# A change to a kernel

A Trainium2 kernel in raw Bass. Each change is traced through the code before it is run; then its result is given, and at the end why.

## The inputs

From the reference program:

~~~python
D_MODEL = 2048
BATCH = 1
SEQ = 256
DEPTH = 2
MIX = D_MODEL
D_MLA = MIX // 2
D_CONV = MIX - D_MLA
N_HEADS = 8
NOPE_DIM = 128
ROPE_DIM = 64
V_DIM = D_MLA // N_HEADS
QK_DIM = NOPE_DIM + ROPE_DIM
Q_LORA = 512
KV_LORA = 256
ROPE_THETA = 10000.0
Q_BLOCK = 128
CONV_K = 31
IN_COLS = Q_LORA + KV_LORA + ROPE_DIM + D_MLA + 2 * D_CONV + D_CONV
EPS = 1e-6
DEPTH_2 = 1
GRID_W = 64
D_MIX = D_MODEL
NH_A = 4
DH_A = D_MIX // 2 // NH_A
W_A = NH_A * DH_A
NH_B = 8
DH_B = (D_MIX - W_A) // NH_B
W_B = NH_B * DH_B
CHUNK = 64
WIN_ROWS_MAX = 8
WIN_COLS = 16
D_FF = ((8 * D_MODEL // 3 + 255) // 256) * 256
CONV_W = 3
N_MOD = 6
N_GATES = 4 * NH_A
IN_SIZES = (W_A, W_A, W_A, W_A, N_GATES, W_B, W_B, W_B)
IN_COLS_2 = sum(IN_SIZES)
IN_SPLITS = tuple(int(s) for s in np.cumsum(IN_SIZES)[:-1])
_drawn_inputs = setup_inputs
def setup_inputs(seed=0):
    out = dict(first_inputs(seed))
    for name, value in second_inputs(seed + 1).items():
        if name != "x":
            out[name + "_2"] = value
    return out
def setup_inputs(seed=0):
    import zlib
    import numpy as np
    out = dict(_drawn_inputs(seed))
    spreads = {}
    factors = {'ada_b': 2.794,
     'q_lat_g': 8.0,
     'kv_lat_g': 3.987,
     'q_norm_g': 8.0,
     'k_norm_g': 8.0,
     'glu_b': 8.0,
     'dw_b': 5.653,
     'conv_ln_g': 3.042,
     'conv_ln_b': 8.0,
     'b_pw': 5.612,
     'g_norm1_2': 8.0,
     'g_head_a_2': 45.2,
     'rpb_2': 8.0,
     'g_norm2_2': 8.0,
     'conv_b_2': 23.698,
     'g_final_2': 8.595}
    for name, (base, spread) in spreads.items():
        noise = np.random.default_rng([zlib.crc32(name.encode()), seed]).standard_normal(out[name].shape)
        drawn = base * np.exp(spread * noise) if base else spread * noise
        out[name] = __import__('jax').numpy.asarray(drawn.astype(out[name].dtype))
    for name, factor in factors.items():
        out[name] = (out[name] * factor).astype(out[name].dtype)
    return out
~~~

## The kernel

This version passes the check below. Parts that the changes do not touch are left out, as marked.

~~~python
from contextlib import ExitStack
import math
import concourse.bass as bass
from concourse import mybir
F32 = mybir.dt.float32
F32R = mybir.dt.float32r
I32 = mybir.dt.int32
ALU = mybir.AluOpType
ACT = mybir.ActivationFunctionType
AX_X = mybir.AxisListType.X
P = 128
T = 256
TT = T // P
# ... lines 14 to 16 left out
NH = 8
# ... lines 18 to 20 left out
DC = 1024
CT = DC // P
TAPS = 31
NHA, DHA = 4, 256
DFF = 5632
FT = DFF // P
GRID = 64
ROWS = T // GRID
WIN_ROWS, WIN_COLS = 8, 16
EPS = 1e-6
FAR = -1e30
CB = 256
UK = 4
UNIT = UK * CB
WB = 512
# ... lines 36 to 60 left out
KQ = KT // QUARTERS
# ... lines 62 to 66 left out
SUM_COLS = 16
# ... lines 68 to 78 left out
    def __init__(self, name, weights, blocks, cols, units, body, kind, hi, lo, col, ada=None, early=False, last_early=False,
                 by_pool=False):
        self.name, self.weights, self.blocks, self.cols = name, weights, blocks, cols
# ... lines 82 to 84 left out
        self.col, self.ada = col, ada
# ... lines 86 to 92 left out
def program(nc, a, out):
    ctx = ExitStack()
    base = -(-nc.sbuf_base // 32) * 32
    with ctx:
        def at(name, kb, shape, dt=F32):
            return nc.alloc_sbuf_tensor_at(name, shape, dt, offset=base + int(kb * 1024))
        def sem(name):
            return ctx.enter_context(nc.semaphore(name))
        def bank(name):
            return ctx.enter_context(nc.psum_tensor(name, [P, 512], F32))
# ... lines 103 to 115 left out
        ident = at("ident", 112, [P, P])
        ones_and_halves = at("ones_and_halves", 112.5, [P, P + CB2])
        ones, halves_of = ones_and_halves[:, 0:P], ones_and_halves[:, P:P + CB2]
# ... lines 119 to 155 left out
        u_pad = at("u_pad", W1 + 16, [P, CT, UW])
# ... lines 157 to 162 left out
        W2 = W1 + 16 + CT * UW * 4 / 1024
        lat = at("lat", W2, [P, 6, T])
        lat_sq = at("lat_sq", W1, [P, 6, T])
        dw_rows = at("dw_rows", W2, [TAPS, LAYERS, DC])
# ... lines 167 to 172 left out
        ln_sq = at("ln_sq", W2 + 12, [P, CT, T])
        sig = at("sig", W2 + 24, [P, 2, T])
        conv = at("conv", W2 + 24, [P, CT, T])
# ... lines 176 to 179 left out
        B1 = W0 + 28
        lower = at("lower", W0 + 26, [P, TT, T])
        scr2 = at("scr2", B1, [P, KT, T])
        qaT = at("qaT", B1, [P, CT, T])
        qbT = at("qbT", B1 + 8, [P, NH, T])
        kbT = at("kbT", B1 + 16, [P, NH, T])
        vb_tok = at("vb_tok", B1 + 24, [P, TT, DC])
        bias = at("bias", B1 + 32, [P, 2, NH, ROWS, GRID])
        logit2 = at("logit2", B1 + 48, [P, HEADS_AHEAD, TT, T])
        probT2 = at("probT2", B1 + 56, [P, 2, TT, T])
# ... lines 190 to 212 stand in the diff
        decay = at("decay", 97, [P, 2, TT, T])
        h_tok = at("h_tok", 101, [P, TT, DHA])
        wts = at("wts", 103, [P, 2, TT, T])
        h_part = at("h_part", 107, [P, TT, DHA])
        h_norm = at("h_norm", 109, [P, TT, DHA])
        G_hi = at("G_hi", W0, [P, FT, T], F32R)
        G_lo = at("G_lo", W0 + 44, [P, FT, T], F32R)
        glu = at("glu", 116, [P, 2, T])
        x_rows = at("x_rows", 80, [P, TT, DM])
        y_rows = at("y_rows", 64, [P, TT, DM])
# ... lines 223 to 237 stand in the diff
        ada_loaded = [sem(f"ada_loaded{s}") for s in range(FSLOTS)]
        w_hi_done = sem("w_hi_done")
        w_split = sem("w_split")
        w_used = sem("w_used")
# ... lines 242 to 258 left out
        stat_ready = sem("stat_ready")
        stat_read = sem("stat_read")
# ... lines 261 to 301 left out
        pad_stored = sem("pad_stored")
        bias_loaded = sem("bias_loaded")
        bias_masked = sem("bias_masked")
# ... lines 305 to 316 stand in the diff
        head_scale = sem("head_scale")
        head_normed = sem("head_normed")
        head_turned = sem("head_turned")
        hA_ready = sem("hA_ready")
        glu_out = sem("glu_out")
        G_hi_done = sem("G_hi_done")
# ... lines 323 to 329 stand in the diff
        rows_loaded = sem("rows_loaded")
        x_done = sem("x_done")
        row_squared = sem("row_squared")
# ... lines 333 to 347 left out
        def plain(start):
            return lambda i, k, B: start + (i * B + k) * CB
        O_ROPE, O_GATE = QLORA + KVLORA, QLORA + KVLORA + ROPE
        O_U, O_CG = O_GATE + DC, O_GATE + 3 * DC
        G = {}
        for l in range(LAYERS):
            wi = a["w_in"][l]
            if l == 0:
                first = G["first"] = product("first", wi, QUARTERS, CB, full, QUARTERS, "a", h_hi, h_lo, plain(0))
            else:
                G["lat", l] = product("lat", wi, 3, CB, full, 3, "a", h_hi, h_lo, plain(0), ada=(2 + 3 * l, 0, 1))
                G["krope", l] = product("krope", wi, 1, ROPE, full, 1, "s", h_hi, h_lo, plain(O_ROPE), ada=(2 + 3 * l, 12, 1))
            G["ua", l] = product("ua", wi, 4, CB, full, 4, "a", h_hi, h_lo,
                                 lambda i, k, B: O_U + (i * (B // 2) + k // 2) * CB + (1 - k % 2) * DC, ada=(2, 0, 1) if l == 0 else (2 + 3 * l, 16, 1))
            G["ub", l] = product("ub", wi, 4, CB, full, 2, "a", h_hi, h_lo,
                                 lambda i, k, B: O_U + 2 * CB + i * CB + (1 - k) * DC, ada=(2, 16, 1) if l == 0 else (3 + 3 * l, 0, 1))
            G["gate", l] = product("gate", wi, 4, CB, full, 4, "a", h_hi, h_lo, plain(O_GATE), by_pool=True)
            G["cgate", l] = product("cgate", wi, 4, CB, full, 4, "a", h_hi, h_lo, plain(O_CG), by_pool=True)
# ... lines 366 to 385 left out
        G["va"] = product("va", w2, 4, CB, full, 2, "b", h_hi, h_lo, plain(O_VA), ada=(9, 16, 1))
        G["oa"] = product("oa", w2, 4, CB, full, 4, "a", h_hi, h_lo, plain(O_OA), ada=(10, 0, 1))
        G["out2b"] = product("out2b", a["w_out_2"][0, DC:2 * DC], 8, CB, full[0:2], 8, "a", qb_hi, qb_lo, plain(0),
                             ada=(10, 16, 1))
        G["out2a"] = product("out2a", a["w_out_2"][0, 0:DC], 8, CB, full[0:2], 4, "a", hA_hi, hA_lo,
                             plain(0), last_early=True)
        G["upa"] = product("upa", a["w_up_2"][0], 2 * UP_FIRST, CB, full, 2, "a", h_hi, h_lo,
                           lambda i, k, B: i * CB + (1 - k) * DFF, ada=(11, 0, 0.5), early=True)
        G["upb"] = product("upb", a["w_up_2"][0], FT - 2 * UP_FIRST, CB, full, 2, "a", h_hi, h_lo,
                           lambda i, k, B: UP_FIRST * CB + i * CB + (1 - k) * DFF, early=True)
# ... lines 396 to 408 left out
        after = {id(g): n for g, n in zip(prods, prods[1:] + [None])}
# ... lines 410 to 417 left out
        uses = ["norm0", "first1", "first3"]
        for l in range(LAYERS):
            if l:
# ... lines 421 to 428 stand in the diff
        ROOT = {n: i for i, n in enumerate(TURNED)}
        def stat_write(pe, use):
            if USE[use]:
                pe.wait_ge(stat_read, USE[use])
        def stat_wait(e, use):
# ... lines 434 to 439 stand in the diff
                                                  "conv_ln_g", "conv_ln_b", "b_pw")])
        par_sources.append([a["b_ada_2"][0], a["g_norm1_2"][0]])
        par_sources.append([a["g_head_a_2"][0], a["g_norm2_2"][0], a["g_final_2"], a["conv_b_2"][0], a["conv_w_2"][0, 0]])
# ... lines 443 to 465 left out
        def first_sums(qt):
            return (bankO, stat)[qt % 2]
        def first_cols(b):
            return (b * CB, CB) if b < 3 else (O_ROPE, ROPE)
# ... lines 470 to 549 left out
        def _(sp):
# ... lines 551 to 561 left out
            def load_first(qt):
                for b, (k0, nk) in enumerate([(KQ * qt, KQ)] * 4):
# ... lines 564 to 566 left out
                    c, cols = first_cols(b)
# ... lines 568 to 606 left out
        def _(pool):
            steps = [0]
            def link(ins):
                steps[0] += 1
                ins.then_inc(pool_step, 1)
                pool.wait_ge(pool_step, steps[0])
            pool.memset(ident[:], 0.0).then_inc(ident_zero, 1)
            pool.wait_ge(ident_zero, 1)
            pool.affine_select(out=ident[:], in_=ident[:], compare_op=ALU.not_equal, fill=1.0, base=0,
                               pattern=[[-1, P]], channel_multiplier=1).then_inc(ident_done, 1)
            pool.memset(eps_t[:], EPS)
            pool.memset(ones[:], 1.0).then_inc(ones_done, 1)
            link(pool.memset(causal[:], 0.0))
            for t in range(TT):
                ins = pool.affine_select(out=causal[:, t, :], in_=causal[:, t, :], compare_op=ALU.is_ge,
                                         fill=FAR, base=P * t, pattern=[[-1, T]], channel_multiplier=1)
# ... lines 623 to 645 left out
            for t in range(TT):
                ins = pool.affine_select(out=lower[:, t, :], in_=lower[:, t, :], compare_op=ALU.is_ge,
                                         fill=FAR, base=-P * t, pattern=[[1, T]], channel_multiplier=-1)
# ... lines 649 to 657 left out
            for r in range(ROWS):
                g0 = GRID * (r % 2)
                for h in range(NH):
                    src = bass.AP(rpb_pad.tensor, (h * (2 * WIN_ROWS - 1) + WIN_ROWS - 1 - r) * PAD,
# ... lines 662 to 666 left out
            for g0 in range(0, P, GRID):
                left = every[g0:g0 + GRID, :, 0:outer]
                link(pool.affine_select(out=left, in_=left, compare_op=ALU.is_ge, fill=FAR,
                                        base=near - (GRID - 1), pattern=[[0, nv], [1, outer]],
                                        channel_multiplier=1))
                right = every[g0:g0 + GRID, :, WIN_COLS:GRID]
                ins = pool.affine_select(out=right, in_=right, compare_op=ALU.is_ge, fill=FAR,
                                        base=(GRID - 1) + near - 1 - WIN_COLS,
# ... lines 675 to 686 stand in the diff
            pool.dma_start(gate_dram.rearrange("(m p) -> p m", p=P), mod[:, 11, :],
                           allow_slow_non_contiguous=True).then_inc(gate_stored, 16)
            pool.wait_ge(gate_stored, 16)
            wait_out(pool, G["upb"])
            pool.dma_start(gate_row[:], gate_dram.partition_broadcast(P)).then_inc(rows_loaded, 16)
            pool.dma_start(final_row[:], a["g_final_2"].partition_broadcast(P)).then_inc(rows_loaded, 16)
        @block.scalar
        def _(act):
            steps = [0]
            def link(ins):
                steps[0] += 1
                ins.then_inc(act_step, 1)
                act.wait_ge(act_step, steps[0])
            for n, v in enumerate((a["c"], a["c_2"])):
                act.dma_start(c_raw[:, n, :], v[0].rearrange("(k j) -> k j", j=AU).unsqueeze(1).to_broadcast(
# ... lines 702 to 705 left out
            for s, vs in enumerate(par_sources):
# ... lines 707 to 716 left out
            act.activation(c16[:], c16_raw[:].unsqueeze(2).to_broadcast([P, FROWS, SUM_COLS]), ACT.Silu).then_inc(c16_done, 1)
            act.dma_start(inv_freq[:], a["inv_freq"].partition_broadcast(P)).then_inc(rope_loaded, 16)
            act.dma_start(pos_i[:], a["positions"][0].rearrange("(t p) -> p t", p=P),
                          allow_slow_non_contiguous=True).then_inc(rope_loaded, 16)
            for x in par_dmas[2:PAR_EARLY]:
                par_load(*x, const_loaded)
            def late_consts(part):
# ... lines 724 to 727 left out
                for l in range(LAYERS):
                    act.dma_start(dw_rows[:, l, :], a["dw_w"][l]).then_inc(const_loaded, 16)
                    for s, v in enumerate((a["q_norm_g"], a["k_norm_g"])):
                        act.dma_start(g_qk[:, l, s, :], v[l, NOPE:QK].partition_broadcast(P)).then_inc(const_loaded, 16)
            def tr_copy(n, dst, gain=1.0):
# ... lines 733 to 739 left out
                act.activation(dst, src, ACT.Copy, scale=gain).then_inc(tr_read, 1)
            def prep(g, i, k, before=None, beside=None, done=None, only=None):
                for u, (k0, nk) in enumerate(g.units):
# ... lines 743 to 747 left out
                    if not g.native:
# ... lines 749 to 752 left out
                        act.activation(w_hi[:, fixed % PARTS, 0:sz], w_raw[:, fixed % RAW, 0:sz],
                                       ACT.Copy).then_inc(w_hi_done, 1)
# ... lines 755 to 759 left out
            def halves(g, dst, func, bias_of=None, view=lambda x: x, beside=None):
                def finish(i, k):
                    wait_full(act, g, i, k)
                    for q in range(2):
                        kw = {} if bias_of is None else {"bias": bias_of(i, k, q)}
                        freed(act.activation(dst(i, k, q), view(half(g, k, q)), func, **kw), g, k)
                ahead(act, g, prep, finish, beside)
            def narrow(g, dst):
                def finish(i, k):
                    wait_full(act, g, i, k)
                    for q in range(2):
                        cols = slice(q * P, (q + 1) * P)
                        freed(act.activation(dst[:, cols], half(g, k, 0)[:, cols], ACT.Copy), g, k)
                ahead(act, g, prep, finish)
            def norm_root(r, buf):
# ... lines 775 to 780 left out
                stat_wait(act, f"norm{r}")
                dst, src = (root[:, 0:TT], stat[:, 0:TT]) if r else (rstd[:, 0, :], stat[:, 0:T])
                act.activation(dst, src, ACT.Sqrt, scale=1.0 / DM, bias=eps_t[:]).then_inc(stat_read, 1)
# ... lines 784 to 804 left out
            def attention(at_, lg, pt):
                def stage(_, s):
# ... lines 807 to 816 left out
                    if 0 <= h < NH:
                        n = NH * at_ + h
                        act.wait_ge(pt_ready, n + 1)
                        act.activation(pt[:, n % 2], bankT[:].rearrange("p (t q) -> p t q", t=TT),
                                       ACT.Copy).then_inc(pt_out, 1)
                return stage
            def split_hi(src, hi):
                act.activation(hi, src, ACT.Copy).then_inc(mix_hi_done, 1)
# ... lines 825 to 827 left out
            def par_copies():
                act.wait_ge(tr_ready, PAR_TR + 1)
                act.activation(par[:, par_first:PB], tr_ring(PAR_TR)[:, par_first:PB], ACT.Copy).then_inc(tr_read, 1)
                tr_copy(PAR_TR + 1, par[:, PB:PB + 220])
                tr_copy(PAR_TR + 2, dwT[:].rearrange("p l c k -> p (l c k)"))
            def first_high(qt, b):
# ... lines 834 to 838 left out
                act.activation(w_hi[:, fixed % PARTS, 0:sz], w_raw[:, fixed % RAW, 0:sz], ACT.Copy).then_inc(w_hi_done, 1)
            def first_out(b):
                wait_full(act, first, 0, b)
                for q in range(2):
                    if b < 3:
                        freed(act.activation(lat[:, 2 * b + q, :], half(first, b, q), ACT.Copy), first, b)
                    else:
                        cols = slice(q * P, (q + 1) * P)
# ... lines 847 to 863 left out
            for l in range(LAYERS):
# ... lines 865 to 885 left out
                def latent_root(_, v, l=l):
                    if v == ROOT_STEP:
                        stat_wait(act, f"lat{l}")
# ... lines 889 to 891 left out
                        ins.then_inc(stat_read, 1)
# ... lines 893 to 909 left out
                act.wait_ge(stat_read, USE[f"mean{l}"] + 1)
# ... lines 911 to 914 left out
                def channel_norm(_, n, l=l, p0=p0):
                    if n == VAR_STEP + 1:
                        stat_wait(act, f"var{l}")
                        act.activation(rstd[:, 0, :], stat[:, 0:T], ACT.Sqrt, scale=1.0 / DC,
                                       bias=eps_t[:]).then_inc(stat_read, 1)
# ... lines 920 to 928 left out
                act.activation(k_tok[:, :, :, NOPE:QK], krope[:].unsqueeze(2).to_broadcast([P, TT, NH, ROPE]),
                               ACT.Copy).then_inc(k_rope_out, 1)
# ... lines 931 to 950 left out
                for t in range(TT):
                    for h in range(NH):
                        ins = act.activation(k_tok[:, t, h, :], k_tok[:, t, h, :], ACT.Copy,
                                             scale=ss[:, 0, t * NH + h:t * NH + h + 1])
# ... lines 955 to 962 left out
                def attend_and_split(_, s, l=l, attend=attend):
                    attend(0, s)
                    if s >= STAGES:
                        act.wait_ge(o_read, NH * (l + 1))
                        j = 4 * (s - STAGES)
                        if j < CT:
# ... lines 969 to 974 left out
            halves(G["qb"], lambda i, k, q: flip(tile_of(qbT, i, k, q, 2))[:, :, ::-1], ACT.Copy, view=flip)
            halves(G["kb"], lambda i, k, q: tile_of(kbT, i, k, q, 2), ACT.Copy)
            halves(G["vb"], lambda i, k, q: vb_tok[:, q, bass.ds(i * (2 * CB) + k * CB, CB)], ACT.Copy)
            attend = attention(2, logit2, probT2)
            halves(G["qa"], lambda i, k, q: tile_of(qaT, i, k, q, 4), ACT.Copy, beside=attend)
            act.wait_ge(o_read, NH * 3)
            narrow(G["mg"], g_T)
            def gate_inputs(_, s):
# ... lines 983 to 986 left out
                for d in range(2):
                    act.activation(i_row[:, d, :], bankT[0:NHA, d * T:(d + 1) * T], ACT.Identity,
                                   bias=g_bias[:, 2 * d:2 * d + 1])
                    ins = act.activation(f_row[:, d, :], bankS[0:NHA, d * T:(d + 1) * T], ACT.Identity,
                                         bias=g_bias[:, 2 * d + 1:2 * d + 2])
                link(ins)
                link(act.activation(l_row[:], f_row[:], ACT.Abs))
# ... lines 994 to 1000 stand in the diff
                    j = 4 * QB_STEPS.index(s)
                    split_hi(qbT[:, j:j + 4, :], qb_hi[:, j:j + 4, :])
            halves(G["oa"], lambda i, k, q: tile_of(oaT, i, k, q, 4), ACT.Sigmoid, beside=queries_high)
            def head_decay(n, h):
                d = n % 2
                act.wait_ge(decay_in, n + 1)
                for t in range(TT):
                    ins = act.activation(decay[:, d, t, :], decay[:, d, t, :], ACT.Exp, bias=a_col[:, d, t, h:h + 1])
                ins.then_inc(decay_done, 1)
# ... lines 1010 to 1016 stand in the diff
                act.wait_ge(num_read, h + 1)
                for t in range(TT):
                    ins = act.activation(h_part[:, t, :], h_tok[:, t, :], ACT.Square, accum_out=hss[:, t:t + 1])
                link(ins)
                act.activation(hss[:], hss[:], ACT.Sqrt, scale=1.0 / DHA, bias=eps_t[:]).then_inc(head_rooted, 1)
            def head_norm(h):
# ... lines 1023 to 1025 left out
                for t in range(TT):
                    ins = act.activation(h_norm[:, t, :], h_tok[:, t, :], ACT.Copy, scale=hroot[:, t:t + 1])
                ins.then_inc(head_normed, 1)
            def head_high(h):
                act.wait_ge(hA_ready, h + 1)
# ... lines 1031 to 1041 stand in the diff
                        head_part(h - 1)
                    if h < NHA:
                        head_decay(2 * h, h)
                        head_decay(2 * h + 1, h)
# ... lines 1046 to 1057 left out
            def glu_act(i, k, g, i0):
                for q in range(2):
                    if k == 0:
                        wait_read(act, g, i, 0, q)
                        act.activation(glu[:, q, :], glu[:, q, :], ACT.Gelu,
                                       bias=par[:, bass.ds(i * 2 + 2 * i0 + PB + 40 + q, 1)]).then_inc(glu_out, 1)
                    else:
                        wait_read(act, g, i, 1, q)
                        act.activation(tile_of(G_hi, i, 0, q, 1, 2 * i0), glu[:, q, :], ACT.Copy).then_inc(G_hi_done, 1)
# ... lines 1067 to 1072 left out
            def row_squares(i, k):
                for t in range(TT):
                    act.wait_ge(x_done, TT * k + t + 1)
                    cols = slice(k * WB, (k + 1) * WB)
# ... lines 1077 to 1080 left out
            act.activation(rsums[:, 0, :], sums[:, 0, :], ACT.Sqrt, scale=1.0 / DM, bias=eps_t[:]).then_inc(row_root, 1)
            act.wait_ge(row_scale, 1)
            for t in range(TT):
                act.activation(y_rows[:, t, 0:DM - WB], y_rows[:, t, 0:DM - WB], ACT.Copy,
                               scale=negmax[:, 0, t:t + 1]).then_inc(y_scaled, 1)
        @block.vector
        def _(dve):
            steps = [0]
            def link(ins):
                steps[0] += 1
                ins.then_inc(dve_step, 1)
                dve.wait_ge(dve_step, steps[0])
# ... lines 1093 to 1102 left out
            def mod_out(n):
                stat_wait(dve, f"mod{n}")
                b = groups[n][2]
                ins = dve.tensor_tensor(by_half(mod[:, n, :]), summed_halves(stat), by_half(par[:, b:b + KT]), ALU.add)
                ins.then_inc(stat_read, 1)
                dve.wait_ge(stat_read, USE[f"mod{n}"] + 1)
# ... lines 1109 to 1128 left out
            def first_tiles(qt, between):
# ... lines 1130 to 1133 left out
                cols = slice(KQ * qt, KQ * (qt + 1))
                sums_ = first_sums(qt)[:, 0:2 * KQ * SUM_COLS].rearrange("p (g t c) -> p g t c", g=2, c=SUM_COLS)[:, :, :, 0]
# ... lines 1136 to 1139 left out
                else:
                    stat_wait(dve, f"first{qt}")
                dve.tensor_tensor(mod[:, 0:2, cols], sums_, bias_, ALU.add).then_inc(done, 1)
# ... lines 1143 to 1186 left out
            def norm_root(r):
                dve.wait_ge(stat_read, USE[f"norm{r}"] + 1)
# ... lines 1189 to 1280 left out
            dve.reduce_sum(halves_of, ident[:].rearrange("p (k c) -> p c k", c=CB2), AX_X).then_inc(halves_done, 1)
# ... lines 1282 to 1316 left out
            for l in range(LAYERS):
# ... lines 1318 to 1338 left out
                def latent_inverse(_, v, l=l):
                    if v == ROOT_STEP + 1:
                        dve.wait_ge(stat_read, USE[f"lat{l}"] + 1)
# ... lines 1342 to 1350 left out
                def convolve(steps, l=l, p0=p0):
                    for n in steps:
                        pair, k = divmod(n, TAPS)
                        for c in range(2):
# ... lines 1355 to 1360 left out
                            else:
                                dve.wait_ge(conv_tap, CT * TAPS * l + 2 * (n - 1) + c + 1)
# ... lines 1363 to 1373 left out
                stat_wait(dve, f"mean{l}")
                dve.wait_ge(conv_tap, CT * TAPS * (l + 1))
                mean = stat[:, 0:T].unsqueeze(1).to_broadcast([P, CT, T])
                dve.scalar_tensor_tensor(out=conv[:], in0=mean, scalar=-1.0 / DC, in1=conv[:], op0=ALU.mult,
                                         op1=ALU.add).then_inc(stat_read, 1)
# ... lines 1379 to 1391 left out
                def k_rotate(l=l):
# ... lines 1393 to 1395 left out
                    dve.tensor_tensor(ss[:, 0, :].rearrange("p (t h) -> p t h", t=TT),
                                      ss[:, 0, :].rearrange("p (t h) -> p t h", t=TT),
                                      ss_rope[:].unsqueeze(2).to_broadcast([P, TT, NH]), ALU.add).then_inc(qk_ss, 1)
# ... lines 1399 to 1411 left out
                def channel_norm(_, n, l=l):
                    if n == VAR_STEP + 2:
                        dve.wait_ge(stat_read, USE[f"var{l}"] + 1)
                        link(dve.reciprocal(rstd[:, 0, :], rstd[:, 0, :]))
                        for c in (0, 4):
                            dve.tensor_tensor(conv[:, c:c + 4, :], conv[:, c:c + 4, :],
                                              rstd[:, 0:1, :].to_broadcast([P, 4, T]), ALU.mult).then_inc(ln_scaled, 1)
# ... lines 1419 to 1441 left out
                def attend_and_split(_, s, attend=attend):
                    attend(0, s)
                    j = 4 * (s - STAGES - 1)
                    if 0 <= j < CT:
# ... lines 1446 to 1463 left out
                    mod_out(8)
            through(G["qa"], none, attend_and_sum)
            way = [lambda r: r, lambda r: r[:, ::-1]]
# ... lines 1467 to 1473 stand in the diff
                    ins = dve.tensor_tensor_scan(way[d](b_row[:, d, :]), one_row[:], way[d](f_row[:, d, :]), 0.0,
                                                 ALU.mult, ALU.add)
                link(ins)
                link(dve.tensor_tensor(i_row[:], i_row[:], b_row[:], ALU.subtract))
                for d in range(2):
                    ins = dve.tensor_tensor_scan(way[d](m_row[:, d, 0, :]), one_row[:], way[d](i_row[:, d, :]), -3e38,
                                                 ALU.mult, ALU.max)
                link(ins)
                link(dve.tensor_tensor(m_row[:, :, 1, :], m_row[:, :, 0, :], b_row[:], ALU.add))
# ... lines 1483 to 1490 stand in the diff
                dve.wait_ge(decay_done, n + 1)
                dve.wait_ge(scores_done, 2 * TT * (n // 2 + 1))
# ... lines 1493 to 1509 stand in the diff
            def head_scaled(h):
                dve.wait_ge(head_rooted, h + 1)
                dve.reciprocal(hroot[:], hss[:]).then_inc(head_scale, 1)
            def head_gate(h):
                dve.wait_ge(head_turned, h + 1)
                for j in range(2):
                    c = 2 * h + j
                    ins = dve.scalar_tensor_tensor(out=hA[:, c, :], in0=turn_bank[:, j * T:(j + 1) * T],
                                                   scalar=par[:, PB + c:PB + c + 1], in1=oaT[:, c, :],
# ... lines 1519 to 1584 left out
            def gain_rows(k):
                cols = slice(k * WB, (k + 1) * WB)
                for t in range(TT):
                    dve.wait_ge(row_squared, TT * k + t + 1)
                    dve.tensor_tensor(y_rows[:, t, cols], x_rows[:, t, cols], final_row[:, cols], ALU.mult).then_inc(row_gained, 1)
            def row_residual(i, k, g=G["down"]):
                cols = slice(k * WB, (k + 1) * WB)
# ... lines 1592 to 1597 left out
                for t in range(TT):
                    freed(dve.tensor_tensor(gated[:], half(g, k, t), gate_row[:, cols], ALU.mult), g, k)
                    wait_read(dve, g, i, k, t)
                    dve.tensor_tensor(x_rows[:, t, cols], x_rows[:, t, cols], gated[:], ALU.add).then_inc(x_done, 1)
# ... lines 1602 to 1615 left out
        def _(pe):
# ... lines 1617 to 1656 left out
            def summed(use, tiles, cols=T):
# ... lines 1658 to 1660 left out
                last.then_inc(stat_ready, 1)
            def reduce_mod(n):
# ... lines 1663 to 1670 left out
                last.then_inc(stat_ready, 1)
            def norm_first(buf):
# ... lines 1673 to 1676 left out
                last.then_inc(stat_ready, 1)
# ... lines 1678 to 1687 left out
            def norm(r):
# ... lines 1689 to 1704 left out
                last.then_inc(stat_ready, 1)
# ... lines 1706 to 1774 left out
            pe.transpose(dst[:, 0:par_first], par_rows[0:par_first, 0, :], ident[0:par_first, 0:par_first]).then_inc(tr_ready, 1)
            def first_reduce(qt):
# ... lines 1777 to 1781 left out
                last.then_inc((first_summed, stat_ready)[qt % 2], 1)
            def first_unit(qt, b):
                n, fixed = first.unit(0, qt, b)
                cols = first_cols(b)[1]
# ... lines 1786 to 1836 left out
            for l in range(LAYERS):
# ... lines 1838 to 1842 left out
                def latent_sums(_, n, l=l):
# ... lines 1844 to 1846 left out
                    if n in (LATENT_STEP, LATENT_STEP + 1):
                        for j in range(3 * (n - LATENT_STEP), 3 * (n - LATENT_STEP) + 3):
                            last = token_sums(0 if j < 4 else TT, lat_sq[:, j, :], j == 0, j in (3, 5))
                        if n == LATENT_STEP + 1:
                            last.then_inc(stat_ready, 1)
# ... lines 1852 to 1864 left out
                def mean(pair, l=l):
                    if pair == 0:
                        stat_write(pe, f"mean{l}")
                    pe.wait_ge(conv_tap, CT * TAPS * l + 2 * TAPS * (pair + 1))
                    for c in (2 * pair, 2 * pair + 1):
                        last = pe.matmul(stat[:, 0:T], ones[:], conv[:, c, :], start=(c == 0), stop=(c == CT - 1))
                    if pair == CT // 2 - 1:
                        last.then_inc(stat_ready, 1)
# ... lines 1873 to 1929 left out
            def gate_inputs(_, s):
# ... lines 1931 to 1934 left out
                for kind, dst in enumerate((bankT, bankS)):
                    for d in range(2):
                        c = 2 * NHA * d + NHA * kind
                        last = pe.matmul(dst[0:NHA, d * T:(d + 1) * T], ident[0:4 * NHA, c:c + NHA], g_T[:],
                                         start=True, stop=True)
                last.then_inc(rows_ready, 1)
            multiply(G["ka"], gate_inputs)
            multiply(G["va"])
# ... lines 1943 to 1983 stand in the diff
                        pe.wait_ge(hA_ready, h - 1)
                    for j in range(2):
                        for t in range(TT):
                            last = pe.transpose(turn_bank[:, j * T + t * P:j * T + (t + 1) * P],
                                                h_norm[:, t, j * P:(j + 1) * P], ident[:])
# ... lines 1989 to 1996 left out
            def rows_out(_, v):
                b = v - len(G["down"].units) - ROWS_FIRST
                if 0 <= b < 8:
                    dst = tr_bank(Y_TR + b)
                    for j in range(4):
                        kt = 4 * (b % 4) + j
                        last = pe.transpose(dst[:, j * P:(j + 1) * P], xT[:, kt, (b // 4) * P:(b // 4 + 1) * P], ident[:])
# ... lines 2004 to 2009 left out
def kernel(**inputs):
# ... lines 2011 to 2016 left out
    a = {n[3:]: nc.dram_tensor(n, v.shape, mybir.dt.from_np(v.dtype), kind="ExternalInput").ap()
# ... lines 2018 to 2022 left out
~~~

## The check

Each version is built for the chip and then run in the instruction-level simulator with its race detector on. The run must end, and the outputs must be finite and agree with the reference within bounds. A version can fail by a data race, a semaphore race, a deadlock, NaN or inf, wrong values, a read of memory that it has not written, or a refusal by the build. The simulator fills memory that was never written with NaN and refuses most reads of bytes that still belong to an earlier tile.

## Change 1, to the kernel above

~~~diff
--- before.py
+++ after.py
@@ -190,23 +190,23 @@
         zrow = at("zrow", B1 + 60, [P, P])
         hA = at("hA", 80, [P, CT, T])
         kaT = at("kaT", B1 + 24, [P, CT, T])
-        va_tok = at("va_tok", B1 + 32, [P, TT, DC])
-        oaT = at("oaT", B1 + 40, [P, CT, T])
+        va_tok = at("va_tok", B1 + 32, [P, TT, NHA, DHA + 1])
+        oaT = at("oaT", B1 + 40 + 32 / 1024, [P, CT, T])
         hA_hi = at("hA_hi", B1 + 24, [P, CT, T], F32R)
         hA_lo = at("hA_lo", 80, [P, CT, T], F32R)
         qb_hi = at("qb_hi", B1 + 16, [P, NH, T], F32R)
         qb_lo = at("qb_lo", B1 + 8, [P, NH, T], F32R)
-        g_T = at("g_T", B1 + 40, [4 * NHA, T])
-        f_row = at("f_row", B1 + 41, [NHA, 2, T])
-        l_row = at("l_row", B1 + 43, [NHA, 2, T])
-        b_row = at("b_row", B1 + 45, [NHA, 2, T])
-        one_row = at("one_row", B1 + 47, [NHA, T])
-        g_bias = at("g_bias", B1 + 48, [NHA, 4])
-        m_row = at("m_row", B1 + 52, [NHA, 2, 2, T])
-        i_row = at("i_row", B1 + 56, [NHA, 2, T])
-        sel = at("sel", B1 + 58, [NHA, NHA, P])
-        a_col = at("a_col", 96, [P, 2, TT, NHA])
-        floor_col = at("floor_col", 96 + 64 / 1024, [P, 2, TT, NHA])
+        g_T = at("g_T", B1 + 40 + 32 / 1024, [4 * NHA, T])
+        f_row = at("f_row", B1 + 41 + 32 / 1024, [NHA, 2, T])
+        l_row = at("l_row", B1 + 43 + 32 / 1024, [NHA, 2, T])
+        b_row = at("b_row", B1 + 45 + 32 / 1024, [NHA, 2, T])
+        one_row = at("one_row", B1 + 47 + 32 / 1024, [NHA, T])
+        g_bias = at("g_bias", B1 + 48 + 64 / 1024, [NHA, 4])
+        m_row = at("m_row", B1 + 56.5, [NHA, 2, 2, T])
+        i_row = at("i_row", 116, [NHA, 2, T])
+        m_spread = at("m_spread", B1 + 48.5, [P, NHA, 2, T])
+        a_col = at("a_col", B1 + 60.5, [P, 2, TT, NHA])
+        floor_col = at("floor_col", B1 + 60.5 + 64 / 1024, [P, 2, TT, NHA])
         den = at("den", 96 + 128 / 1024, [P, 2, TT])
         hss = at("hss", 96 + 160 / 1024, [P, TT])
         hroot = at("hroot", 96 + 192 / 1024, [P, TT])
@@ -223,15 +223,17 @@
         gate_row = at("gate_row", 96, [P, DM])
         final_row = at("final_row", 104, [P, DM])
         gated = at("gated", 116, [P, WB])
-        banks_g = [[bank(f"gemm{p}{q}") for q in range(2)] for p in range(2)]
-        stat = bank("stat")
-        bankS, bankT, bankO = bank("bankS"), bank("bankT"), bank("bankO")
+        quad = ctx.enter_context(nc.psum_tensor("quad", [P, 4, 512], F32))
+        bankO, gemm01, bankT, stat = (quad[:, n, :] for n in range(4))
+        banks_g = [[bank("gemm00"), gemm01], [bank("gemm10"), bank("gemm11")]]
+        bankS = bank("bankS")
         ring3 = [bankS, bankT, bankO]
         score_banks = [bankS, banks_g[0][1]]
         o_banks = [bankO, banks_g[1][1]]
-        num_banks = [bankO, banks_g[0][1]]
+        num_banks = [[bankO, gemm01], [bankT, stat]]
         turn_bank = banks_g[1][1]
         gate_dram = nc.dram_tensor("gate_dram", [DM], F32).ap()
+        rows_dram = nc.dram_tensor("rows_dram", [3, NHA, 2, T], F32).ap()
         rpb_pad = nc.dram_tensor("rpb_pad", [NH * (2 * WIN_ROWS - 1), PAD], F32).ap()
         w_loaded = [sem(f"w_loaded{s}") for s in range(RAW)]
         g_free = [sem("g_free0"), sem("g_free1")]
@@ -305,12 +307,14 @@
         rows_ready = sem("rows_ready")
         soft_ready = sem("soft_ready")
         rows_done = sem("rows_done")
-        row_bcast = sem("row_bcast")
+        rows_stored = sem("rows_stored")
+        rows_spread = sem("rows_spread")
         scores_done = sem("scores_done")
         decay_in = sem("decay_in")
         decay_done = sem("decay_done")
         wts_ready = sem("wts_ready")
         num_read = sem("num_read")
+        den_in = sem("den_in")
         den_done = sem("den_done")
         part_done = sem("part_done")
         head_rooted = sem("head_rooted")
@@ -323,7 +327,10 @@
         G_ready = sem("G_ready")
         stored = sem("stored")
         gate_bias_loaded = sem("gate_bias_loaded")
-        sel_done = sem("sel_done")
+        ones_row_done = sem("ones_row_done")
+        va_ones = sem("va_ones")
+        floor_done = sem("floor_done")
+        num_ready = sem("num_ready")
         rope_padded = sem("rope_padded")
         glu_tap = sem("glu_tap")
         gate_stored = sem("gate_stored")
@@ -421,8 +428,7 @@
                 uses += [f"norm{l}", f"lat{l}", f"mod{2 + 3 * l}", f"mean{l}", f"var{l}", f"mod{3 + 3 * l}"]
             else:
                 uses += ["lat0", "mean0", "var0", "mod2", "mod3"]
-        uses += ["norm2", "mod8", "mod9", "cols"]
-        uses += [f"den{h}" for h in range(NHA)]
+        uses += ["norm2", "mod8", "mod9"]
         uses += ["norm3", "mod11"]
         USE = {n: i for i, n in enumerate(uses)}
         TURNED = [n for n in uses if n[:4] == "norm" and n != "norm0" or n[:3] == "lat"]
@@ -434,6 +440,7 @@
             e.wait_ge(stat_ready, USE[use] + 1)
         X_TR, PAR_FIRST, PAR_TR, KR_TR, QK_TR, Y_TR = 0, 8, 9, [12, 29], [13, 30], 46
         TWO_BANKS = 12
+        ROWS_SPREAD = 16 * (1 + 4 * TT)
         par_sources = []
         for l in range(LAYERS):
             par_sources.append([a[n][l] for n in ("ada_b", "norm_g", "q_lat_g", "kv_lat_g", "glu_b", "dw_b",
@@ -675,12 +682,21 @@
                                         pattern=[[0, nv], [-1, outer]], channel_multiplier=-1)
                 ins.then_inc(bias_masked, 1)
             pool.wait_ge(o_read, NH * 3)
-            link(pool.memset(sel[:], 0.0))
-            link(pool.affine_select(out=sel[:], in_=sel[:], compare_op=ALU.not_equal, fill=1.0, base=0,
-                                    pattern=[[-1, NHA], [0, P]], channel_multiplier=1))
             pool.dma_start(g_bias[:], a["b_gates_2"][0].rearrange("(k r) -> r k", r=NHA),
                            allow_slow_non_contiguous=True).then_inc(gate_bias_loaded, 16)
-            pool.memset(one_row[:], 1.0).then_inc(sel_done, 1)
+            pool.memset(one_row[:], 1.0).then_inc(ones_row_done, 1)
+            pool.memset(va_tok[:, :, :, DHA:DHA + 1], 1.0).then_inc(va_ones, 1)
+            pool.wait_ge(rows_done, 1)
+            pool.dma_start(rows_dram[0], i_row[:]).then_inc(rows_stored, 16)
+            for x in range(2):
+                pool.dma_start(rows_dram[1 + x], m_row[:, :, x, :]).then_inc(rows_stored, 16)
+            pool.wait_ge(rows_stored, 48)
+            pool.dma_start(m_spread[:], rows_dram[1].partition_broadcast(P)).then_inc(rows_spread, 16)
+            for d in range(2):
+                for x, col in ((0, a_col), (2, floor_col)):
+                    for t in range(TT):
+                        pool.dma_start(col[:, d, t, :], rows_dram[x, :, d, t * P:(t + 1) * P].rearrange("h p -> p h"),
+                                       allow_slow_non_contiguous=True).then_inc(rows_spread, 16)
             pool.wait_ge(gap_summed, 3)
             pool.memset(acc_of(GAP_MOD[3] + 1)[:], 0.0).then_inc(ada_zeroed, 1)
             pool.wait_ge(stat_read, USE["mod11"] + 1)
@@ -994,7 +1010,7 @@
                 link(act.activation(l_row[:], l_row[:], ACT.Exp, scale=-1.0))
                 act.activation(l_row[:], l_row[:], ACT.Ln, bias=1.0).then_inc(soft_ready, 1)
             halves(G["ka"], lambda i, k, q: tile_of(kaT, i, k, q, 4), ACT.Copy, beside=gate_inputs)
-            halves(G["va"], lambda i, k, q: va_tok[:, q, bass.ds(i * (2 * CB) + k * CB, CB)], ACT.Copy)
+            halves(G["va"], lambda i, k, q: va_tok[:, q, bass.ds(i * 2 + k, 1), 0:DHA].rearrange("p a b -> p (a b)"), ACT.Copy)
             act.wait_ge(rows_done, 1)
             def queries_high(_, s):
                 if s in QB_STEPS:
@@ -1010,7 +1026,7 @@
             def head_part(h):
                 act.wait_ge(den_done, h + 1)
                 for t in range(TT):
-                    ins = act.activation(h_part[:, t, :], num_banks[0][:, t * DHA:(t + 1) * DHA], ACT.Copy,
+                    ins = act.activation(h_part[:, t, :], num_banks[0][t][:, 0:DHA], ACT.Copy,
                                          scale=den[:, 0, t:t + 1])
                 ins.then_inc(part_done, 1)
             def head_root(h):
@@ -1031,11 +1047,8 @@
                 split_hi(hA[:, 2 * h:2 * h + 2, :], hA_hi[:, 2 * h:2 * h + 2, :])
             def mlstm(_, s):
                 if s == 0:
-                    stat_wait(act, "cols")
-                    act.activation(a_col[:].rearrange("p d t h -> p (d t h)"), stat[:, 0:4 * NHA], ACT.Copy)
-                    act.activation(floor_col[:].rearrange("p d t h -> p (d t h)"), stat[:, 4 * NHA:8 * NHA], ACT.Exp,
-                                   scale=-1.0).then_inc(stat_read, 1)
-                    act.wait_ge(stat_read, USE["cols"] + 1)
+                    act.wait_ge(rows_spread, ROWS_SPREAD)
+                    act.activation(floor_col[:], floor_col[:], ACT.Exp, scale=-1.0).then_inc(floor_done, 1)
                 h, step = divmod(s, 3)
                 if step == 0:
                     if 1 <= h <= NHA:
@@ -1467,7 +1480,7 @@
             pairT = lambda x: x.rearrange("p (s t) -> p s t", s=TT)
             def gate_rows():
                 dve.wait_ge(soft_ready, 1)
-                dve.wait_ge(sel_done, 1)
+                dve.wait_ge(ones_row_done, 1)
                 link(dve.scalar_tensor_tensor(out=f_row[:], in0=f_row[:], scalar=0.0, in1=l_row[:],
                                               op0=ALU.min, op1=ALU.subtract))
                 for d in range(2):
@@ -1483,8 +1496,9 @@
                 dve.tensor_scalar(m_row[:, :, 0, :], m_row[:, :, 0, :], -1.0, None, ALU.mult).then_inc(rows_done, 1)
             def head_decay(n):
                 h, d = divmod(n, 2)
-                dve.wait_ge(row_bcast, h + 1)
-                dve.tensor_tensor(decay[:, d], bankT[:, d * T:(d + 1) * T].unsqueeze(1).to_broadcast([P, TT, T]),
+                if n == 0:
+                    dve.wait_ge(rows_spread, ROWS_SPREAD)
+                dve.tensor_tensor(decay[:, d], m_spread[:, h, d, :].unsqueeze(1).to_broadcast([P, TT, T]),
                                   (lower, causal)[d][:], ALU.add).then_inc(decay_in, 1)
             def head_weights(n):
                 d = n % 2
@@ -1493,17 +1507,19 @@
                 dve.scalar_tensor_tensor(out=wts[:, d], in0=pairT(bankS[:]), scalar=DHA ** -0.5, in1=decay[:, d],
                                          op0=ALU.mult, op1=ALU.mult).then_inc(wts_ready, 1)
             def head_den(h):
-                stat_wait(dve, f"den{h}")
-                sums_ = stat[:, 0:2 * TT].rearrange("p (d t) -> p d t", d=2)
+                dve.wait_ge(num_ready, h + 1)
+                if h == 0:
+                    dve.wait_ge(floor_done, 1)
+                sums_ = quad[:, :, DHA].rearrange("p (d t) -> p d t", d=2)
                 link(dve.scalar_tensor_tensor(out=den[:], in0=sums_, scalar=-1.0, in1=floor_col[:, :, :, h],
                                               op0=ALU.mult, op1=ALU.max))
-                dve.tensor_tensor(den[:], den[:], sums_, ALU.max).then_inc(stat_read, 1)
-                dve.wait_ge(stat_read, USE[f"den{h}"] + 1)
+                dve.tensor_tensor(den[:], den[:], sums_, ALU.max).then_inc(den_in, 1)
+                dve.wait_ge(den_in, h + 1)
                 dve.reciprocal(den[:], den[:]).then_inc(den_done, 1)
             def head_sum(h):
                 dve.wait_ge(part_done, h + 1)
                 for t in range(TT):
-                    ins = dve.scalar_tensor_tensor(out=h_tok[:, t, :], in0=num_banks[1][:, t * DHA:(t + 1) * DHA],
+                    ins = dve.scalar_tensor_tensor(out=h_tok[:, t, :], in0=num_banks[1][t][:, 0:DHA],
                                                    scalar=den[:, 1, t:t + 1], in1=h_part[:, t, :],
                                                    op0=ALU.mult, op1=ALU.add)
                 ins.then_inc(num_read, 1)
@@ -1943,41 +1959,27 @@
             multiply(G["oa"])
             reduce_mod(9)
             def mlstm(_, s):
-                if s == 0:
-                    pe.wait_ge(rows_done, 1)
-                    pe.wait_ge(sel_done, 1)
-                    stat_write(pe, "cols")
-                    for x, rows in enumerate((i_row[:], m_row[:, :, 1, :])):
-                        for d in range(2):
-                            for t in range(TT):
-                                j = ((x * 2 + d) * TT + t) * NHA
-                                last = pe.matmul(stat[:, j:j + NHA], rows[:, d, t * P:(t + 1) * P], ident[0:NHA, 0:NHA],
-                                                 start=True, stop=True)
-                    last.then_inc(stat_ready, 1)
                 h, step = divmod(s, 3)
                 if step == 0 and h < NHA:
                     if h:
                         pe.wait_ge(wts_ready, 2 * h)
-                    pe.matmul(bankT[:], sel[:, h, :], m_row[:, :, 0, :], start=True, stop=True).then_inc(row_bcast, 1)
                     for t in range(TT):
                         for j in range(2):
                             pe.matmul(bankS[:, t * T:(t + 1) * T], kaT[:, 2 * h + j, t * P:(t + 1) * P],
                                       qaT[:, 2 * h + j, :], start=(j == 0), stop=(j == 1)).then_inc(scores_done, 1)
                 if step == 2 and h < NHA:
-                    stat_write(pe, f"den{h}")
                     if h:
                         pe.wait_ge(num_read, h)
+                    else:
+                        pe.wait_ge(va_ones, 1)
+                        stat_write(pe, "norm3")
                     for d in range(2):
                         pe.wait_ge(wts_ready, 2 * h + d + 1)
                         for t in range(TT):
                             for r in range(TT):
-                                pe.matmul(num_banks[d][:, t * DHA:(t + 1) * DHA], wts[:, d, r, t * P:(t + 1) * P],
-                                          va_tok[:, r, h * DHA:(h + 1) * DHA], start=(r == 0), stop=(r == TT - 1))
-                            c = d * TT + t
-                            for r in range(TT):
-                                last = pe.matmul(stat[:, c:c + 1], wts[:, d, r, t * P:(t + 1) * P], ones[:, 0:1],
-                                                 start=(r == 0), stop=(r == TT - 1))
-                    last.then_inc(stat_ready, 1)
+                                last = pe.matmul(num_banks[d][t][:, 0:DHA + 1], wts[:, d, r, t * P:(t + 1) * P],
+                                                 va_tok[:, r, h, :], start=(r == 0), stop=(r == TT - 1))
+                    last.then_inc(num_ready, 1)
                 if step == 2 and 1 <= h <= NHA:
                     pe.wait_ge(head_normed, h)
                     if h >= 2:
~~~

### Trace

1. Hunks in order.
 - Layout: `va_tok` becomes `[P, TT, NHA, DHA + 1]`. `oaT` and the gate rows shift by 32 bytes. `m_row`, `i_row`, `a_col` and `floor_col` move, `m_spread` is new, and `sel` goes.
 - PSUM: `quad` holds bankO, gemm01, bankT and stat. `num_banks` is indexed by [d][t]. `rows_dram` is new.
 - Semaphores: `row_bcast` and `sel_done` go. `rows_stored`, `rows_spread`, `den_in`, `ones_row_done`, `va_ones`, `floor_done` and `num_ready` come.
 - `uses` loses "cols" and "den{h}". `ROWS_SPREAD = 16 * (1 + 4 * TT)`.
 - Pool: ones column, three stores, nine loads.
 - ScalarE: `va_tok` destination, `head_part` source, `floor_col` Exp.
 - VectorE: `gate_rows` wait, `head_decay`, `head_den`, `head_sum`.
 - PE: column and broadcast matmuls go, and the numerator grows to 257 columns.

2. Layout in bytes from B1. `va_tok` is 2*4*257*4 = 8224, so 32 KiB to 40 KiB+32. `oaT` is 8192, to 48 KiB+32. `g_T`, `f_row`, `l_row`, `b_row` and `one_row` sit inside oaT's span, ending at 48 KiB+32. `g_bias` at 48 KiB+64 takes 16 bytes. `m_spread` is 4*2*256*4 = 8192, so 48.5 to 56.5. `m_row` is 4096, to 60.5. `a_col` and `floor_col` take 64 bytes each from 60.5. No two simultaneous owners meet here.

3. Is an older tenant still alive? `m_row` covers `zrow` (60 to 60.5) and the tail of `probT2`; `m_spread` covers `logit2`. The act stream passes `act.wait_ge(o_read, NH * 3)` before the gate rows, and `rows_done` descends from that through `soft_ready`. The rpb padding served by `zrow` feeds the bias of the same attention. `i_row` at 116 (2 KiB) shares bytes with `glu` and `gated`. `glu` belongs to the up product, after the heads, and DVE itself waits on `rows_spread`, which follows the stores. Other tenants of 116 would be in left-out lines.

4. Does oaT overwrite rows still in use? Act holds `act.wait_ge(rows_done, 1)` before `halves(G["oa"], ...)`, so `f_row`, `b_row` and `one_row` are finished. What the pool DMAs read afterwards, `i_row` and `m_row`, is outside oaT. `G_lo` ends at W0+88 = B1+60 and is written only in the up product. `floor_col` ends 128 bytes past zrow's end; W0 is left out, so the total cannot be formed.

5. Row contents. `gate_rows` links `i_row -= b_row` and `m_row[..., 1, :] = m + b`, then negates slot 0 with `rows_done`. Thus dram 0 = i-b, 1 = -m, 2 = m+b. Loads take x = 0 to `a_col` and x = 2 to `floor_col`; dram 1 spreads to `m_spread`. Floor gets Exp with scale -1, as the removed code did. Source `rows_dram[x, :, d, t*P:...]` turned to [128, 4] matches `col[:, d, t, :]`.

6. Counts. Stores: 1 + 2 = 3, wait 48, the whole total. Loads: 1 + 2*2*2 = 9, giving 144; ROWS_SPREAD = 16*(1+8) = 144. The DMA page of the Trainium skill asks for a wait on completion before a dependent DMA; `pool.wait_ge(rows_stored, 48)` is that wait. Both readers wait for the full 144, so no partial count can satisfy them.

7. Can Pool stall something by waiting on `rows_done`? The work behind it includes the zeroing of `acc_of(GAP_MOD[3] + 1)`. The group 11 contribution begins at `upa`, after the heads. `rows_done` needs `soft_ready` and `ones_row_done`, the latter issued before Pool's new wait. The `gap_summed` producers are left out, but no printed line makes `rows_done` depend on that memset. No cycle shows.

8. PSUM banks. Quad (4), gemm00, gemm10, gemm11 and bankS total eight, the old number. Quad order is bankO, gemm01, bankT, stat; `num_banks` gives (0,0), (0,1), (1,0), (1,1) in exactly the order of `"p (d t)"`. A 257-column output is 1028 bytes, inside one bank. Each group now owns a bank, so `start=(r == 0)` clears no neighbour's bits.

9. The read `quad[:, :, DHA]` crosses four banks in one VectorE instruction; the advanced page of the Trainium skill says trn2 allows reading several PSUM banks in one instruction. It is the only PSUM input of each instruction. It waits `num_ready` h+1, carried by the last of the 16 matmuls, and matmuls complete in order.

10. Reuse of these banks. Head 0: `stat_write(pe, "norm3")` waits for stat_read = USE["norm3"], which now directly follows mod9, so mod9's read is over. gemm01 is written after wts_ready 1, a DVE increment later than DVE's score reads of that bank, and that chain passes act's decay 0. bankT's last printed reader was act's `gate_inputs`, earlier than that. Heads 1 to 3: `num_read` h comes from `head_sum`, after `part_done`, so act's reads of t = 0, 1 and DVE's reads are all over. Norm3 later depends on the hA product, hence on head 3's read. Norm3's own count is the same index on all engines, since "cols" and "den" vanish from `uses` and no printed use remains.

11. Did PE lose protection with `rows_done`? The first scores write bankS and read kaT. Act's gate reads and ka copies precede its va reads, whose frees the oa product needs to reuse the banks. Act is strict FIFO, so a later free covers the earlier instructions. The exact wait in `multiply` is left out.

12. `decay` reuse: `head_decay` for head h+1 lost `row_bcast`. The earlier readers are act's Exp, covered by DVE's `decay_done` wait, and `head_weights` on DVE itself, covered by the `num_ready` wait in `head_den`, which PE raises behind its `wts_ready` waits. `wts` reuse is still held by `scores_done`: at head 1 it needs 8, from matmuls behind head 0's numerators. bankS is still held by `wts_ready` 2h.

13. va_tok. Trip i=0, k=0 writes head 0; i=0, k=1 head 1; i=1, k=1 head 3, columns 0..255, [P, 256] as source. Column 256 comes from Pool's memset; PE waits `va_ones`. The data half is ordered through act's later decay and wts_ready. Every one of the 257 moving columns is therefore written.

14. den: the first op is linked, the second raises `den_in`, and the wait h+1 precedes the reciprocal. `floor_done` is awaited at h = 0. Rewriting at h+1 follows `num_ready`, itself behind `num_read` h, behind act's use of `den`. Sums of wts by a ones column equal the former sums. `a_col` reaches act's Exp bias after act's own `rows_spread` wait at s == 0.

15. Types: stat and the others are now access patterns rather than tensors; the printed uses slice, unsqueeze or rearrange, which a pattern allows. `partition_broadcast` on a three-dimensional source is new; its definition is not shown, and the Trainium skill does not say.

16. Weighing: no printed line gives a fault. The riskiest new access is the four-bank column read, closed by `dve.wait_ge(num_ready, h + 1)` together with PE's `num_read` and "norm3" waits. Residual doubt lies in bytes at 116 and beyond B1+60.5, and in unseen helpers taking `stat`. The forecast is a pass.

Verdict before the run: it passes the check (chance of passing: 82 in 100).

### Result

The version passed the check. It also gave the right result on a Trainium2 chip.

## Why change 1 passed

A near version failed with a data race:

~~~text
RaceCondition: Single-core race (core 0)
WRITE(g_T_137) without proper synchronization with prior op WRITE(va_tok_131) which is Pool instruction #126, but this WRITE is only synchronized with Pool instructions through #123.
Prior Instruction I-2414 :  PL Memset out=[dt.float32@va_tok_131_set+256:[[2056, 128], [257, 8]]] mode=Const constant=1065353216  update:S[va_ones]++1
Current Instruction I-4139 : ACT Activation wait:S[w_used]>=340 out=[dt.float32@g_T_137_set:[[256, 16], [1, 128]]] in=[dt.float32@gemm00_set:[[512, 16], [1, 128]], 0, 1, 0] func=ActivationFunctionType.Copy  update:S[g_free0]++1
~~~

From that version to this one:

~~~diff
--- before.py
+++ after.py
@@ -197,15 +197,15 @@
         qb_hi = at("qb_hi", B1 + 16, [P, NH, T], F32R)
         qb_lo = at("qb_lo", B1 + 8, [P, NH, T], F32R)
-        g_T = at("g_T", B1 + 40, [4 * NHA, T])
-        f_row = at("f_row", B1 + 41, [NHA, 2, T])
-        l_row = at("l_row", B1 + 43, [NHA, 2, T])
-        b_row = at("b_row", B1 + 45, [NHA, 2, T])
-        one_row = at("one_row", B1 + 47, [NHA, T])
-        g_bias = at("g_bias", B1 + 48, [NHA, 4])
+        g_T = at("g_T", B1 + 40 + 32 / 1024, [4 * NHA, T])
+        f_row = at("f_row", B1 + 41 + 32 / 1024, [NHA, 2, T])
+        l_row = at("l_row", B1 + 43 + 32 / 1024, [NHA, 2, T])
+        b_row = at("b_row", B1 + 45 + 32 / 1024, [NHA, 2, T])
+        one_row = at("one_row", B1 + 47 + 32 / 1024, [NHA, T])
+        g_bias = at("g_bias", B1 + 48 + 64 / 1024, [NHA, 4])
         m_row = at("m_row", B1 + 56.5, [NHA, 2, 2, T])
         i_row = at("i_row", 116, [NHA, 2, T])
         m_spread = at("m_spread", B1 + 48.5, [P, NHA, 2, T])
-        a_col = at("a_col", 96, [P, 2, TT, NHA])
-        floor_col = at("floor_col", 96 + 64 / 1024, [P, 2, TT, NHA])
+        a_col = at("a_col", B1 + 60.5, [P, 2, TT, NHA])
+        floor_col = at("floor_col", B1 + 60.5 + 64 / 1024, [P, 2, TT, NHA])
         den = at("den", 96 + 128 / 1024, [P, 2, TT])
         hss = at("hss", 96 + 160 / 1024, [P, TT])
~~~

The ones column makes `va_tok` 2 × 4 × 257 × 4 = 8224 bytes, so from B1+32 KiB it ends at B1+40 KiB+32. `pool.memset(va_tok[:, :, :, DHA:DHA + 1], 1.0)` writes its last element, 256 + 7 × 257 = 2055, at B1+40 KiB+28. No wait orders act's `narrow(G["mg"], g_T)` against this memset. Both only follow `o_read` at `NH * 3`, and `va_ones` is awaited only by PE, and only at head 0's numerators.

`g_T = at("g_T", B1 + 40 + 32 / 1024, ...)` keeps it right: the tile starts exactly where `va_tok` ends. In the near version `g_T` stood at B1+40, so those four bytes were also column 7 of `g_T`. The message names that pair: Memset I-2414 (Pool #126) against Activation I-4139, ordered with Pool only through #123. A late memset would put 1.0 into the gate rows (harm on a chip likely, not run).

The rule, from the code's sizes and the message: two unordered accesses, at least one of them a write, must share no bytes. `oaT` already started at B1+40 KiB+32 in the near version.

The same hunk moves `a_col` and `floor_col` from 96, where Pool DMAs now write them soon after `rows_done`, to B1+60.5. No message covers that move, and any older tenant of 96 is not printed.

The trace in hindsight. The forecast was right. Step 2 decided it: `va_tok` to "40 KiB+32", with the gate rows shifted clear. It never set the memset against the `g_T` write, the one boundary the near run shows as dangerous, and step 13 followed that memset only to PE's `va_ones` wait. Step 9 is false in "the last of the 16 matmuls": d, t and r give 2 × 2 × 2 = 8 per head; the order it claims still holds.

Steps 3, 7, 10 and 11 rested partly on left-out lines: tenants of 116, the producers of `gap_summed`, other users of bankT, and the wait in `multiply`. The pass settles for this build the doubts on space, on the three-dimensional `partition_broadcast` and on helpers that take `stat`; the right result on the chip supports the four-bank read.

To carry over. When a tile placed at a hand-computed address gains a column, recompute its end in bytes and compare it with the start of each neighbour. Where they overlap, look for a wait between the last use of the one tile, reads included, and the first write of the other.
